# A change to a kernel

A Trainium2 kernel in raw Bass. Each change is traced through the code before it is run; then its result is given, and at the end why.

## The inputs

From the reference program:

~~~python
D_MODEL = 1024
BATCH = 1
SEQ = 512
DEPTH = 2
A_HEADS = 4
A_HEAD_DIM = 64
A_WIDTH = A_HEADS * 2 * A_HEAD_DIM
Q_BLOCK = 128
B_WIDTH = 512
B_GROUPS = 4
B_GROUP_DIM = B_WIDTH // B_GROUPS
B_CHUNK = 128
C_HEADS = 8
C_HEAD_DIM = 64
C_WIDTH = C_HEADS * C_HEAD_DIM
C_PATTERNS = ((128, 1), (512, 4), (2048, 16))
C_BLOCK = 128
N_BRANCH = 3
BRANCH_WIDTH = 512
IN_COLS = 4 * A_WIDTH + 3 * B_WIDTH + 4 * C_WIDTH + N_BRANCH * D_MODEL
ROPE_THETA = 500000.0
ROPE_FRAC = 4
EPS = 1e-6
HEAD_DIM = 64
GROUP_HEADS = 4
GROUP_WIDTH = GROUP_HEADS * HEAD_DIM
N_GROUPS = 4
MIX_WIDTH = N_GROUPS * GROUP_WIDTH
BLOCK = 128
NEG_INF = -1e30
FOX_H = GROUP_HEADS
FOX_BIAS_INIT = 3.0
MLA_H = GROUP_HEADS
MLA_Q_RANK = D_MODEL // 4
MLA_KV_RANK = D_MODEL // 8
MLA_NOPE = HEAD_DIM
MLA_ROPE = HEAD_DIM // 2
MLA_V = HEAD_DIM
ROPE_THETA_2 = 10000.0
SB_H = GROUP_HEADS
SWA_H = GROUP_HEADS
SWA_KV_H = 2
WINDOW = 128
D_FF = ((8 * D_MODEL + 767) // 768) * 256
ALPHA = (2.0 * DEPTH) ** 0.25
def setup_inputs(seed=0):
    out = dict(first_inputs(seed))
    for name, value in second_inputs(seed + 1).items():
        if name != "x":
            out[name + "_2"] = value
    return out
def setup_inputs(seed=0):
    import zlib
    import numpy as np
    out = dict(_drawn_inputs(seed))
    spreads = {}
    factors = {'lam_k1': 2.705,
     'lam_q2': 2.928,
     'subln_g': 3.949,
     'sgu_ln_g': 7.19,
     'sgu_ln_b': 8.0,
     'fox_b_f_2': 64.0,
     'mla_g_q_2': 8.0,
     'mla_g_kv_2': 7.242,
     'swa_sinks_2': 7.216,
     'mix_g_2': 5.257}
    for name, (base, spread) in spreads.items():
        noise = np.random.default_rng([zlib.crc32(name.encode()), seed]).standard_normal(out[name].shape)
        drawn = base * np.exp(spread * noise) if base else spread * noise
        out[name] = __import__('jax').numpy.asarray(drawn.astype(out[name].dtype))
    for name, factor in factors.items():
        out[name] = (out[name] * factor).astype(out[name].dtype)
    return out
~~~

## The kernel

This version passes the check below. Parts that the changes do not touch are left out, as marked.

~~~python
import math
from contextlib import ExitStack
import concourse.bass as bass
from concourse import mybir
F32 = mybir.dt.float32
F32R = mybir.dt.float32r
I32 = mybir.dt.int32
ALU = mybir.AluOpType
ACT = mybir.ActivationFunctionType
AX = mybir.AxisListType
DEPTH = 2
SEQ = 512
D = 1024
P = 128
NB = SEQ // P
# ... lines 16 to 47 left out
C_IDENT, C_ONES, C_NTRI, C_NONES, C_ROPE1, C_ROPE2, C_UPPER = (P * i for i in range(7))
C_SEL = 7 * P
C_INV = C_SEL + 4 * P
C_KEEP = C_INV + 8
# ... lines 52 to 68 left out
    def wait(self, value=None):
        self.eng.wait_ge(self.sem, self.n if value is None else value)
# ... lines 71 to 76 left out
TOTAL2 = {"unit_done": B2_UNITS, "tile_out0": MIX_TILES[0] + 22, "tile_out1": MIX_TILES[1] + 22,
# ... lines 78 to 80 left out
          "sb_ln": 16, "sb_sp": 16, "sb_cum": 16, "sb_sum": 12, "sb_prob": 16, "gate_ln": 1, "gate_ready": 1,
# ... lines 82 to 88 left out
def program(nc, x_in, pos_in, const_in, mask_in, swa_in, rope2_in, col_in, w_in, row1_in,
            row2_in, out):
    ctx = ExitStack()
    with ctx:
        base = nc.sbuf_base
        top = [(base + 31) // 32 * 32]
        addr = {}
        def sb(name, shape, dt=F32, at=None):
            size = 4
            for s in shape[1:]:
                size *= s
            offset = top[0] if at is None else at
            addr[name] = offset
            if at is None:
                top[0] += (size + 31) // 32 * 32
            return nc.alloc_sbuf_tensor_at(name, shape, dt, offset=offset)
        names = {}
        def sem(name):
            made = ctx.enter_context(nc.semaphore(name))
            names[made.num] = name
            return made
# ... lines 110 to 113 left out
        w_lo = [sb(f"w_lo{s}", [P, UNIT], F32R, at=addr[f"raw_w{s}"]) for s in range(RAW)]
        w_hi = [sb(f"w_hi{s}", [P, UNIT], F32R) for s in range(RAW)]
        act_hi = sb("act_hi", [P, 12, SEQ], F32R)
        act_lo = sb("act_lo", [P, 12, SEQ], F32R)
        const = sb("const", [P, C_KEEP])
        ident_r = sb("ident_r", [P, P], F32R)
        sbmask = sb("sbmask", [P, P])
        sbmask_r = sb("sbmask_r", [P, P], F32R, at=addr["sbmask"])
        causal = sb("causal", [P, SEQ])
        mult = sb("mult", [P, SEQ])
        swa = sb("swa", [P, 4, 2 * P])
        cos = sb("cos", [P, SEQ])
# ... lines 126 to 130 left out
        junk = sb("junk", [P, D], at=addr["ext0"])
# ... lines 132 to 136 left out
        prob = [sb(f"prob{i}", [P, SEQ]) for i in range(2)]
        pn = [sb(f"pn{i}", [P, SEQ]) for i in range(2)]
        pT = [sb(f"pT{i}", [P, SEQ]) for i in range(2)]
        sz = [sb(f"sz{i}", [P, SEQ]) for i in range(2)]
        z_t = sb("z_t", [P, SEQ])
        nrm = sb("nrm", [P, SEQ])
        rope_a = sb("rope_a", [P, SEQ])
        rope_b = sb("rope_b", [P, SEQ])
        ytmp = sb("ytmp", [P, SEQ])
        rot_t = [sb(f"rot_t{i}", [P, SEQ], at=addr["swa"] + 4 * SEQ * i) for i in range(2)]
        hn = [sb(f"hn{tb}", [P, D], at=shared + 4 * D * (tb % 2) + 16 * D * (tb // 2)) for tb in range(NB)]
        gain_row = sb("gain_row", [P, D], at=addr["z_t"])
        gain_diag = [sb("gain_diag0", [P, KD, P], at=addr["act_hi"]), sb("gain_diag1", [P, KD, P], at=addr["sz0"])]
        hn1 = [sb(f"hn1_{tb}", [P, D], at=addr["act_hi"] + 4 * D * tb) for tb in range(NB)]
        ln_row = sb("ln_row", [P, 2 * D], at=addr["pn0"])
        high = 10 * 4 * SEQ
        extra_at = [(addr["act_hi"] + high, addr["act_lo"] + high), (addr["act_lo"], addr["act_lo"] + 4 * UNIT),
                    (addr["vs0"], addr["vs0"] + 4 * UNIT)]
        extra_raw = [sb(f"extra_raw{i}", [P, UNIT], at=at[0]) for i, at in enumerate(extra_at)]
        extra_lo = [sb(f"extra_lo{i}", [P, UNIT], F32R, at=at[0]) for i, at in enumerate(extra_at)]
        extra_hi = [sb(f"extra_hi{i}", [P, UNIT], F32R, at=at[1]) for i, at in enumerate(extra_at)]
        mrg_hi = sb("mrg_hi", [P, KD, SEQ], F32R, at=shared)
        mrg_lo = sb("mrg_lo", [P, KD, SEQ], F32R, at=shared + KD * SEQ * 4)
        rowp_at = addr["rowp"]
# ... lines 161 to 163 left out
        cq_t = [sb(f"cq_t{i}", [P, SEQ], at=addr[name]) for i, name in enumerate(("mult", "vs0"))]
        qr_t = sb("qr_t", [P, SEQ], at=addr["act_hi"] + 11 * 4 * SEQ)
        ps = [ctx.enter_context(nc.psum_tensor(f"bank{i}", [P, SEQ], F32)) for i in range(8)]
        PT, S, T, R, O = ps[0:2], ps[2:4], ps[4:6], ps[6], ps[7]
        TOK = ps[2:6]
        sel_r = sb("sel_r", [P, 4 * P], F32R, at=addr["const"] + 4 * C_SEL)
        cum_r = sb("cum_r", [P, SEQ], F32R, at=addr["ext2"])
        ext_r = [sb(f"ext_r{i}", [P, SEQ], F32R, at=addr[f"ext{i}"]) for i in range(1, 4)]
        q_two = [[act_hi[:, 10 + m, :] for m in range(2)], [sb("q_two", [P, SEQ], F32R, at=addr["qs1"]), ext_r[0]]]
        k_two = [[act_lo[:, 10 + m, :] for m in range(2)], ext_r[1:3]]
        k_lo = [[sb(f"k_lo{2 * i + m}", [P, SEQ], F32R, at=at) for m, at in enumerate(pair)]
                for i, pair in enumerate(((addr["ks0"], addr["ks1"]), (addr["rope_b"], addr["const"] + 4 * C_SEL)))]
        q_lo = sb("q_lo", [P, SEQ], F32R, at=addr["qs0"])
        sq_tmp = rope_b
# ... lines 178 to 183 stand in the diff
        neg_ones = const[:, C_NONES:C_NONES + P]
        rope1 = const[:, C_ROPE1:C_ROPE1 + P]
        rot_sign = small[:, 10:11]
        rope2 = const[:, C_ROPE2:C_ROPE2 + P]
        raw_loaded = [sem(f"raw_loaded{s}") for s in range(RAW)]
        extra_loaded = [sem(f"extra_loaded{i}") for i in range(2)]
        x_loaded = [sem(f"x_loaded{tb}") for tb in range(NB)]
        ident_loaded = sem("ident_loaded")
        params_loaded = sem("params_loaded")
        cols_loaded = sem("cols_loaded")
# ... lines 194 to 250 left out
        sb_sp = sem("sb_sp")
        sb_cum = sem("sb_cum")
        sb_sum = sem("sb_sum")
# ... lines 254 to 276 left out
        TURN = {n: r for r, n in enumerate(RING)}
# ... lines 278 to 280 left out
        def stored_at(n):
            if n < first_unit(DEPTH):
                return n
            layer, unit = divmod(n - first_unit(DEPTH), B2_UNITS)
# ... lines 285 to 299 left out
        def entry_banks(e, tb):
            if e in ENTRY_FF:
                return ((R, S[0]), PT, (R, S[0]), T)[tb]
            return ((R, O), PT, (R, O), PT if e in ENTRY1 else S)[tb]
# ... lines 304 to 329 left out
        def entry_lo(dve, e, tb, halves=(0, 1)):
            for half in halves:
                dve.wait_ge(xt_hi, place(e, tb, half))
                nc.vector.tensor_tensor(block_of(h_lo, half, tb), by_k(entry_banks(e, tb)[half]),
                                        block_of(h_hi, half, tb).bitcast(F32), ALU.subtract).then_inc(xt_lo, 1)
# ... lines 335 to 365 left out
        def tile_part(pe, n, b, before, ks, kt=KD, mov=None, at=0, done=unit_done):
# ... lines 367 to 378 left out
        def tile_columns(pe, e, n, b, before, part):
# ... lines 380 to 386 left out
            for k in range(KD):
                if k % 4 == 0:
                    pe.wait_ge(xt_lo, 2 * NB * e + 4 * part + 3 + k // 4)
# ... lines 390 to 398 left out
        def tok_block(n, j, tb, kts, st_hi, st_lo, banks=TOK):
# ... lines 400 to 406 left out
        def tok_unit(pe, n0, j, units, kts, st_hi, st_lo, before, banks=TOK):
# ... lines 408 to 419 left out
        def tok_group_by_block(pe, n0, units, kts, st_hi, st_lo, before, operand, after, banks=TOK):
# ... lines 421 to 425 left out
        def tok_rest_by_block(pe, n0, units, kts, st_hi, st_lo, after, banks=TOK):
# ... lines 427 to 492 left out
        SWA, MLA, SB, FOX = range(4)
        KIND = (SWA, SWA, MLA, MLA, SB, SB, FOX, FOX)
        SOFTMAX = {0: 0, 1: 1, 2: 2, 3: 3, 6: 4, 7: 5}
        SB0 = KIND.index(SB)
# ... lines 497 to 503 left out
        for step in range(STEPS):
# ... lines 505 to 519 left out
        LATE = {0: "wv", 2: "cq", 4: "ckv", 7: "uv0", 10: "uv1", 11: "e1", 14: "sv0", 18: "sv1", 19: "e3",
# ... lines 521 to 536 left out
        DEST = {"wq0": wq_t[0], "wq1": wq_t[1], "wk": wk_t, "ckv": ckv_t, "cq0": cq_t[0], "cq1": cq_t[1],
# ... lines 538 to 557 left out
        def w_of(a, j):
            return 8 * (a - SB0) + 2 * j
        def banks(a, qb):
            if KIND[a] == SB:
                return (S, T)[qb % 2]
            return PT if a == N_ATT - 1 and qb % 2 == 0 else S
# ... lines 564 to 567 left out
        def softplus_at(j):
            return pn if j % 2 else (rope_a, ext[3])
        def sums_of(a, j):
            return 6 * (a - SB0) + 2 * j
# ... lines 572 to 576 left out
        def step_before(a, qb, steps=1):
# ... lines 578 to 581 left out
        def sync_program(sp):
# ... lines 583 to 599 left out
            sp.dma_start(const[:, 0:2 * P], const_in[:, 0:2 * P]).then_inc(ident_loaded, 16)
# ... lines 601 to 607 left out
            sp.dma_start(cos[:, :].bitcast(I32), pos_in.partition_broadcast(P)).then_inc(pos_loaded, 16)
            sp.dma_start(const[:, C_INV:C_KEEP], const_in[:, C_INV:C_KEEP]).then_inc(inv_loaded, 16)
            sp.dma_start(const[:, 2 * P:C_SEL], const_in[:, 2 * P:C_SEL]).then_inc(params_loaded, 16)
# ... lines 611 to 624 left out
            def place1(at, n):
                for f in range(N_ATT):
                    for which, tile in enumerate("qk"):
                        if head_unit(tile, f) == n:
                            sp.wait_ge(qk_ready, at(qk_ready, 2 * f + which + 1))
                            for m in range(2):
# ... lines 631 to 634 left out
                                if which:
                                    lo = k_lo[f % 2][m]
                                    sp.dma_start(lo[other, :].bitcast(F32), lo[own, :].bitcast(F32)).then_inc(qk_placed, 16)
# ... lines 638 to 657 left out
            for stage in range(2 * DEPTH):
                layer, n0 = stage % DEPTH, first_unit(stage)
                at = Counts(names, stage)
                for n in range(n0 if stage else RAW, first_unit(stage + 1)):
                    if n not in EXTRA:
                        load(n)
                    if stage < DEPTH:
# ... lines 665 to 670 left out
                        if n == n0 + PARAMS1:
# ... lines 672 to 674 left out
                            else:
                                sp.dma_start(const[:, C_SEL:C_INV], const_in[:, C_SEL:C_INV]).then_inc(sel_loaded, 16)
                                sp.dma_start(swa[:, :, :], swa_in.rearrange("p (h c) -> p h c", h=4)).then_inc(swa_loaded, 16)
                                sp.dma_start(gain_row[:, :], row2_in[0, 0, :, 0:D]).then_inc(final_loaded, 16)
                                sp.dma_start(cos[:, :], rope2_in[0, :, :]).then_inc(rope2_loaded, 16)
# ... lines 680 to 930 left out
        def scalar_block1(act, st, layer):
# ... lines 932 to 997 left out
            for g in range(4):
# ... lines 999 to 1005 left out
                if layer == 0 and g == 1:
                    act.wait_ge(angles_ready, 1)
                    nc.scalar.activation(sin[:, :], raw_t[0][:, :], ACT.Sin).then_inc(rope_ready, 1)
                    nc.scalar.activation(cos[:, :], raw_t[1][:, :], ACT.Sin).then_inc(rope_ready, 1)
# ... lines 1010 to 1044 left out
            def softmax_exp(a, qb, m):
                u, nk = 8 * a + 2 * qb + m, (qb + 1) * P
                act.wait_ge(max_ready, at(max_ready, u + 1))
                nc.scalar.activation(prob[m][:, 0:nk], prob[m][:, 0:nk], ACT.Exp, scale=-1.0,
# ... lines 1049 to 1145 left out
        def vector_block1(dve, st, layer):
            at, n0, e = Counts(names, layer), layer * B1_UNITS, ENTRY1[layer]
            def residual(tb, c=1):
                if layer:
                    tok_wait(dve, at(tok_ready, (NB - 1) * (c - 2)), tb, n0)
                    cols = slice(c * SEQ, (c + 1) * SEQ)
                    nc.vector.tensor_tensor(x[:, tb, cols], x[:, tb, cols], TOK[tb][:, :], ALU.add).then_inc(tok_out, 1)
            def lam_dots():
# ... lines 1154 to 1156 left out
                nc.vector.tensor_reduce(small[:, 4:6], ytmp[:, 0:2 * HD].rearrange("p (a d) -> p a d", a=2),
                                        AX.X, ALU.add).then_inc(lam_exp, 1)
            def rotation_angles():
# ... lines 1160 to 1162 left out
                st.wait(st(nc.vector.tensor_copy(sin[:, :], cos[:, :].bitcast(I32))))
                st.wait(st(nc.vector.tensor_scalar(sine, sin[:, :], const[:, C_INV:C_INV + 1], None, ALU.mult)))
                big = 1.5 * 2.0 ** 23
                st.wait(st(nc.vector.tensor_scalar(sin[:, :], sine, 1.0 / (2 * math.pi), big, ALU.mult, ALU.add)))
                st.wait(st(nc.vector.tensor_scalar(sin[:, :], sin[:, :], big, None, ALU.subtract)))
# ... lines 1168 to 1170 left out
                p3 = two_pi - p1 - p2
                for part in (p1, p2, p3):
                    st.wait(st(nc.vector.scalar_tensor_tensor(out=sine, in0=sin[:, :], scalar=-part, in1=sine,
                                                              op0=ALU.mult, op1=ALU.add)))
                st.wait(st(nc.vector.tensor_scalar(sine, sine, math.pi, -math.pi, ALU.min, ALU.max)))
                st.wait(st(nc.vector.tensor_scalar(cosine, sine, -1.0, None, ALU.mult)))
                st.wait(st(nc.vector.tensor_tensor(cosine, sine, cosine, ALU.max)))
                nc.vector.tensor_scalar(cosine, cosine, -1.0, math.pi / 2, ALU.mult, ALU.add).then_inc(angles_ready, 1)
                st(nc.vector.tensor_reduce(rot_sign, rope1, AX.X, ALU.add))
            def fixed_tables():
# ... lines 1181 to 1186 stand in the diff
                nc.vector.memset(ytmp[:, :], 0.0).then_inc(zeros_ready, 1)
                dve.wait_ge(ident_loaded, 16)
                gain_diagonal(dve, 0)
            if layer:
                dve.wait_ge(gain_ready, 2 * (layer + 1))
                rms_entry(dve, e, n0, residual)
            else:
                first_entry(dve, e, n0, lam_dots)
            for which in range(2):
                clear = nc.vector.memset(rot_t[which][:, :], 0.0)
# ... lines 1197 to 1200 left out
            st.wait(st(nc.vector.tensor_tensor(small[:, 8:9], small[:, 6:7], small[:, 7:8], ALU.subtract)))
            st(nc.vector.tensor_tensor(small[:, 8:9], small[:, 8:9], colp[:, P1_INIT:P1_INIT + 1], ALU.add))
# ... lines 1203 to 1207 left out
            upper = const[:, C_UPPER:C_UPPER + P].unsqueeze(1).to_broadcast([P, 4, P])
            st(nc.vector.tensor_tensor(sgw, sgw, upper, ALU.mult))
            for tb in range(NB):
# ... lines 1211 to 1213 left out
                nc.vector.tensor_scalar(ext[tb][:, :], ext[tb][:, :], small[:, 12 + tb:13 + tb], None, ALU.add) \
# ... lines 1215 to 1219 left out
            for tb in range(NB):
# ... lines 1221 to 1223 left out
                nc.vector.tensor_tensor(ext[tb][:, :], ext[tb][:, :], rowp[:, SEQ:2 * SEQ], ALU.add) \
                  .then_inc(vb_ready, 1)
            def split_y(i):
                st.wait(st(nc.vector.tensor_copy(act_hi[:, i, :], ytmp[:, :])))
                nc.vector.tensor_tensor(act_lo[:, i, :], ytmp[:, :], act_hi[:, i, :].bitcast(F32), ALU.subtract) \
                  .then_inc(y_ready, 1)
            for g in range(4):
                dve.wait_ge(z_ready, at(z_ready, g + 1))
                nc.vector.scalar_tensor_tensor(out=sz[1][:, :], in0=z_t[:, :], scalar=1.0, in1=PT[1][:, :],
                                               op0=ALU.add, op1=ALU.mult).then_inc(tile_out[1], 1)
# ... lines 1234 to 1240 left out
                nc.vector.tensor_tensor(rope_a[:, :].rearrange("p (c t) -> p c t", c=NB),
                                        R[:, :].rearrange("p (c t) -> p c t", c=NB), bias, ALU.add).then_inc(r_out, 1)
                dve.wait_ge(r_out, at(r_out, g + 1))
                dve.wait_ge(tile_out[0], at(tile_out[0], g + 1))
                st.wait(st(nc.vector.scalar_tensor_tensor(out=rope_a[:, :], in0=rope_a[:, :], scalar=0.5, in1=gelu_u[g % 2][:, :],
                                                          op0=ALU.mult, op1=ALU.mult)))
                dve.wait_ge(tile_out[1], at(tile_out[1], g + 1))
                st.wait(st(nc.vector.tensor_tensor(ytmp[:, :], rope_a[:, :], sz[1][:, :], ALU.mult)))
# ... lines 1249 to 1252 left out
            def rotate(tile, f):
# ... lines 1254 to 1260 left out
                st(nc.vector.tensor_tensor(rope_a[:, :], raw_t[which][:, :], cos[:, :], ALU.mult))
                st.wait(st(nc.vector.tensor_tensor(rot_t[which][:, :], rot_t[which][:, :], sin[:, :], ALU.mult)))
                st.wait(st(nc.vector.tensor_tensor(rope_a[:, :], rope_a[:, :], rot_t[which][:, :], ALU.add)))
                for m in range(2):
                    last = st(nc.vector.tensor_copy(two[m][:, :], rope_a[:, :]))
                st.wait(last)
                if which:
                    for m in range(2):
                        own = slice(HD * m, HD * m + HD)
                        last = nc.vector.tensor_tensor(k_lo[f % 2][m][own, :], rope_a[own, :], two[m][own, :].bitcast(F32),
                                                       ALU.subtract)
# ... lines 1272 to 1274 left out
                else:
                    nc.vector.tensor_tensor(q_lo[:, :], rope_a[:, :], two[0][:, :].bitcast(F32), ALU.subtract) \
                      .then_inc(qk_ready, 1)
            def row_max(a, qb, m):
# ... lines 1279 to 1282 left out
                masked_max(banks1(a, qb)[m][:, 0:nk], (causal if a < N_A else mult)[:, SEQ - nk:SEQ], prob[m][:, 0:nk],
                           small[:, 24 + 2 * qb + m:25 + 2 * qb + m]).then_inc(max_ready, 1)
            def silu_z(f):
                dve.wait_ge(z_ready, at(z_ready, 4 + f + 1))
                b = head_unit("z", f) % 2
                nc.vector.scalar_tensor_tensor(out=sz[f % 2][:, :], in0=z_t[:, :], scalar=1.0, in1=PT[b][:, :],
                                               op0=ALU.add, op1=ALU.mult).then_inc(tile_out[b], 1)
            def normalise(a, qb):
# ... lines 1291 to 1296 left out
                if a < N_A:
                    st.wait(st(nc.vector.tensor_scalar(small[:, 41:42], small[:, 41:42], small[:, 8:9], None, ALU.mult)))
                    st.wait(st(nc.vector.tensor_scalar(prob[1][:, 0:nk], prob[1][:, 0:nk], small[:, 41:42], None, ALU.mult)))
                    nc.vector.scalar_tensor_tensor(out=pn[0][:, 0:nk], in0=prob[0][:, 0:nk], scalar=small[:, 40:41],
                                                   in1=prob[1][:, 0:nk], op0=ALU.mult, op1=ALU.subtract) \
                      .then_inc(probs_normed, 1)
                else:
                    st.wait(st(nc.vector.tensor_scalar(pn[0][:, 0:nk], prob[0][:, 0:nk], small[:, 40:41], None, ALU.mult)))
                    nc.vector.tensor_scalar(pn[1][:, 0:nk], prob[1][:, 0:nk], small[:, 41:42], None, ALU.mult) \
                      .then_inc(probs_normed, 1)
            def split_squares(a):
                dve.wait_ge(sq_parts, at(sq_parts, a + 1))
                st.wait(st(nc.vector.tensor_copy(act_hi[:, 9, :], nrm[:, :])))
                nc.vector.tensor_tensor(sq_lo[:, :], nrm[:, :], act_hi[:, 9, :].bitcast(F32), ALU.subtract).then_inc(sq_ready, 1)
            def epilogue(a, finish=True):
                z = head_unit("z", a)
                dve.wait_ge(tile_out[z % 2], at(tile_out[z % 2], before1(z) + 1))
                if a < N_A:
                    dve.wait_ge(rs_ready, at(rs_ready, a + 1))
                    st.wait(st(nc.vector.tensor_tensor(rope_a[:, :], ext[0][:, :], nrm[:, :], ALU.mult)))
                    st.wait(st(nc.vector.scalar_tensor_tensor(out=ytmp[:, :], in0=rope_a[:, :], scalar=small[:, 9:10],
                                                              in1=sz[a % 2][:, :], op0=ALU.mult, op1=ALU.mult)))
                else:
                    dve.wait_ge(pv_done, at(pv_done, 4 * a + 4))
                    nc.vector.scalar_tensor_tensor(out=ytmp[:, :], in0=O[:, :], scalar=0.5, in1=sz[a % 2][:, :],
# ... lines 1322 to 1355 left out
            for mm in range(KD):
                if mm == 0 and layer + 1 < DEPTH:
                    gain_diagonal(dve, layer + 1)
                for i in range(3):
# ... lines 1360 to 1365 left out
                    if i:
                        st.wait(st(nc.vector.tensor_tensor(total, total, term, ALU.add)))
# ... lines 1368 to 1371 left out
                nc.vector.tensor_tensor(mrg_lo[:, mm, :], total, mrg_hi[:, mm, :].bitcast(F32), ALU.subtract).then_inc(merged, 1)
# ... lines 1373 to 1376 left out
            for tb in range(NB):
                tok_wait(dve, at(tok_ready, NB - 1), tb, n0 + B1_OUT + 4)
                nc.vector.tensor_tensor(x[:, tb, 0:SEQ], x[:, tb, 0:SEQ], TOK[tb][:, :], ALU.add).then_inc(tok_out, 1)
        def tensor_block2(pe, layer):
            at, n0, e, ff = Counts(names, DEPTH + layer), first_unit(DEPTH + layer), ENTRY2[layer], ENTRY_FF[layer]
            def part(name, ks):
                t, (n, pos), kt, mov = TILE[name], WHERE[name], B2_KT.get(name, KD), None
                if kt < KD:
                    pe.wait_ge(latent_ready, at(latent_ready, 3 if kt == 1 else 2))
                    i = 10 if kt == 1 else 8
                    mov = (act_hi[:, i:i + 2, :], act_lo[:, i:i + 2, :])
# ... lines 1388 to 1401 left out
            def sum_squares(name, squares):
                pe.wait_ge(sq_ready, at(sq_ready, SQUARES[name]))
                r_free(name)
                bank = S[1] if name == "e7" else R
# ... lines 1406 to 1419 left out
            def bank_wait(a, qb, m):
                if KIND[a] == SB:
                    w = w_of(a, qb)
                    if m:
                        return
                    if w == 0:
                        pe.wait_ge(max_ready, at(max_ready, u_of(SB0 - 1, NB - 1, 1) + 1))
                    elif w == 2:
                        pe.wait_ge(t_out, at(t_out, u_of(SB0 - 1, NB - 1, 1) + 1))
                    else:
                        pe.wait_ge(sb_prob, at(sb_prob, w - 2))
                elif (a, qb) == (SB0 + 2, 0):
                    pe.wait_ge(sb_prob, at(sb_prob, w_of(a - 1, NB - 1)))
# ... lines 1433 to 1438 left out
            def scores(a, qb):
# ... lines 1440 to 1444 left out
                S = banks(a, qb)
                for m in range(2):
                    bank_wait(a, qb, m)
                    rows = slice(HD * m, HD * m + HD)
                    last = nc.tensor.matmul(S[m][:, 0:nk], q[rows, block_q], k[rows, k0:k1], start=True, stop=(kind == SWA))
                    if kind == SWA:
                        last.then_inc(scores_ready, 1)
                for m in range(2):
                    h = head_of(a, m)
                    if kind == FOX:
                        nc.tensor.matmul(S[m][:, 0:nk], sel_r[:, h * P:(h + 1) * P], cum_r[:, 0:nk],
                                         start=False, stop=True).then_inc(scores_ready, 1)
                    elif stacked(a, qb):
                        if m == 0 and (qb == 0 or a % 2 == 0):
                            pe.wait_ge(stack_placed[a % 2], at(stack_placed[a % 2], (112, 96)[a % 2]))
                        nc.tensor.matmul(S[m][:, 0:nk], qr_two[2 * m + a % 2][0:STACK, block_q], kr_two[0:STACK, 0:nk],
                                         start=False, stop=True).then_inc(scores_ready, 1)
                    elif kind == MLA:
                        r0 = HD * m + 32 * (a % 2)
                        r = slice(r0, r0 + 32)
                        nc.tensor.matmul(S[m][:, 0:nk], qr_t[r, block_q], z_t[r, 0:nk], start=False, stop=True,
# ... lines 1466 to 1489 left out
            def sb_scores_of(a, j):
                lo = (NB - 1 - j) * P
                if j == 0:
                    operands_wait(a)
                bank_wait(a, j, 0)
                q, k, S = DEST[q_name(a)], DEST[k_name(a)], banks(a, j)
                for m in range(2):
                    rows = slice(HD * m, HD * m + HD)
                    nc.tensor.matmul(S[m][:, lo:SEQ], k[rows, lo:lo + P], q[rows, lo:SEQ], start=True, stop=False)
                for m in range(2):
                    nc.tensor.matmul(S[m][:, lo:lo + P], ident_r[:, :], sbmask_r[:, :], start=False, stop=True) \
                      .then_inc(sb_scores, 1)
            def sb_between(a, j):
# ... lines 1503 to 1513 stand in the diff
                kb, lo = NB - 1 - j, (NB - 1 - j) * P
                if j == 0:
                    v_wait(a)
                pe.wait_ge(sb_prob, at(sb_prob, w_of(a, j) + 2))
                for m in range(2):
                    rows = slice(HD * m, HD * m + HD)
                    last = nc.tensor.matmul(O[rows, lo:SEQ], vs[a % 2][:, kb, rows], sb_weights_at(j)[m][:, lo:SEQ],
                                            start=(j == 0), stop=(j == NB - 1), skip_group_check=True)
                last.then_inc(pv_done, 1)
            def step_scores(step):
                (sb_scores_of if is_sb(step) else scores)(*divmod(step, NB))
            def between(step):
                if is_sb(step):
                    sb_between(*divmod(step, NB))
                else:
                    probs_transpose(*divmod(step, NB), 0)
                    probs_transpose(*divmod(step, NB), 1)
            def weighted_v(step):
                (sb_pv if is_sb(step) else pv)(*divmod(step, NB))
            def fill(step, half):
                for name in dict.fromkeys(name for name, k in PARTS[step, half]):
                    part(name, [k for other, k in PARTS[step, half] if other == name])
            def late_work(name):
                if name == "cq":
                    sum_squares(name, sz[0])
# ... lines 1539 to 1544 left out
            def out_block(j, tb):
                return tok_block(n0 + B2_WO + j, j, tb, KD, act_hi, act_lo, WO_BANKS[0])
            first_tiles(pe, e, n0, (at(tile_out[0], 0), at(tile_out[1], 0)))
            part(FIRST[2], range(KD))
# ... lines 1549 to 1590 left out
            for tb in range(NB):
                if tb == NB - 1:
                    pe.wait_ge(r_out, at(r_out, R2["e7"] + 1))
                last = tok_block(n0 + B2_WO + 3, 0, tb, KD, act_hi, act_lo, WO_BANKS[1])
# ... lines 1595 to 1597 left out
            for tb in range(NB):
                last = tok_block(n0 + B2_WO + 4, 3, tb, KD, act_hi, act_lo, WO_BANKS[0])
# ... lines 1600 to 1603 left out
            tok_rest_by_block(pe, n0 + B2_WO + 4, 4, KD, act_hi, act_lo, after_mix, WO_BANKS[1])
# ... lines 1605 to 1607 left out
            for hf in range(2):
                units, tiles = n0 + B2_PART[hf], FF_PARTS[hf]
                for j in range(tiles):
                    done = [tiles_before + FF_FIRST[hf] + j for tiles_before in MIX_TILES]
                    if hf == 0 and j == 0:
                        first_tiles(pe, ff, units, (at(tile_out[0], done[0]), at(tile_out[1], done[1])))
                        continue
                    for t in range(2):
                        tile_part(pe, units + 2 * j + t, t, at(tile_out[t], done[t]), range(KD))
                for c in range(2):
                    g, args = 2 + 2 * hf + c, (tiles // 2, tiles, act_hi, act_lo)
# ... lines 1619 to 1624 left out
        def scalar_block2(act, st, layer):
# ... lines 1626 to 1665 left out
            def rstd(name, dst, width):
                act.wait_ge(r_ready, at(r_ready, R2[name] + 1))
                nc.scalar.activation(dst[:, :], (S[1] if name == "e7" else R)[:, :], ACT.Ln, scale=1.0 / width, bias=EPS).then_inc(r_out, 1)
# ... lines 1669 to 1697 left out
            def sb_softplus(a, j):
                lo, w = (NB - 1 - j) * P, w_of(a, j)
                for m in range(2):
                    el = prob[m][:, lo:SEQ]
                    act.wait_ge(sb_scores, at(sb_scores, w + m + 1))
                    if w == 0:
                        act.wait_ge(probs_normed, at(probs_normed, NB * SB0))
                    else:
                        act.wait_ge(sb_sp, at(sb_sp, w + m - 1))
                    st.wait(st(nc.scalar.activation(el, banks(a, j)[m][:, lo:SEQ], ACT.Abs)))
                    st.wait(st(nc.scalar.activation(el, el, ACT.Exp, scale=-1.0)))
                    nc.scalar.activation(el, el, ACT.Ln, bias=1.0).then_inc(sb_ln, 1)
            def sb_weights(a, j):
                lo, w = (NB - 1 - j) * P, w_of(a, j)
                for m in range(2):
                    act.wait_ge(sb_cum, at(sb_cum, w + m + 1))
# ... lines 1714 to 1797 left out
        def ln_entry(dve, st, e, i, n, residual):
            split_to(dve, n)
            dve.wait_ge(ln_rows_loaded, 16 * (i + 1))
            for tb in range(NB):
                residual(tb)
                gained = ln_gain(st, i, tb)
                if tb == NB - 1:
# ... lines 1805 to 1809 left out
                    continue
# ... lines 1811 to 1818 left out
        def residual_sum(dve, before, n_end, c, scale, tb, sums, banks=TOK):
# ... lines 1820 to 1822 left out
            nc.vector.scalar_tensor_tensor(out=x[:, tb, cols], in0=x[:, tb, cols], scalar=scale,
                                           in1=banks[tb][:, :], op0=ALU.mult, op1=ALU.add, **acc).then_inc(tok_out, 1)
        def centre(dve, done, tb):
            dve.wait_ge(tok_out, done)
            nc.vector.tensor_scalar(small[:, 52 + tb:53 + tb], small[:, 2 * tb:2 * tb + 1],
                                    small[:, 2 * tb + 1:2 * tb + 2], -1.0 / D, ALU.add, ALU.mult).then_inc(ln_centre, 1)
# ... lines 1829 to 1835 left out
        def vector_block2(dve, st, layer):
            at, n0, e, ff = Counts(names, DEPTH + layer), first_unit(DEPTH + layer), ENTRY2[layer], ENTRY_FF[layer]
            def last_out(tb):
                tok_wait(dve, at(tok_ready, -(NB - 1)), tb, n0)
                nc.vector.tensor_tensor(x[:, tb, SEQ:D], x[:, tb, SEQ:D], TOK[tb][:, :], ALU.add).then_inc(tok_out, 1)
# ... lines 1841 to 1846 left out
            if layer == 0:
                dve.wait_ge(sel_loaded, 16)
                st(nc.vector.tensor_copy(sel_r[:, :], const[:, C_SEL:C_SEL + 4 * P]))
                dve.wait_ge(rope2_loaded, 32)
                st.wait(st(nc.vector.tensor_reduce(rot_sign, rope2, AX.X, ALU.add)))
# ... lines 1852 to 1856 left out
            def row_max(a, qb, m):
# ... lines 1858 to 1863 left out
                if (a, qb) == (SB0 + 2, 0):
                    dve.wait_ge(sb_sp, at(sb_sp, TOTAL2["sb_sp"]))
                elif (a, qb) == (SB0 + 2, 1):
                    dve.wait_ge(sb_cum, at(sb_cum, TOTAL2["sb_cum"]))
                mask = swa[:, head_of(a, m), 2 * P - nk:2 * P] if KIND[a] == SWA else causal[:, SEQ - nk:SEQ]
                top_ = masked_max(banks(a, qb)[m][:, 0:nk], mask, probs_at(a, qb)[m][:, 0:nk], nm)
# ... lines 1870 to 1875 left out
            def normalise(a, qb):
# ... lines 1877 to 1881 left out
                if KIND[a] == SWA:
                    st.wait(st(nc.vector.tensor_tensor(l, l, small[:, 44:46], ALU.add)))
# ... lines 1884 to 1886 left out
                if (a, qb) == (SB0 + 2, 0):
                    dve.wait_ge(sb_cum, at(sb_cum, TOTAL2["sb_cum"]))
# ... lines 1889 to 1891 left out
            def rotate(name, buf, dst):
                dve.wait_ge(rot_loaded[buf], at(rot_loaded[buf], 128 if name == "qr" else 96))
                rot = rot2[name]
                st(nc.vector.tensor_tensor(rope_a[:, :], raw_t[buf][:, :], cos[:, :], ALU.mult))
                st.wait(st(nc.vector.tensor_tensor(rot[:, :], rot[:, :], sin[:, :], ALU.mult)))
                nc.vector.tensor_tensor(dst[:, :], rope_a[:, :], rot[:, :], ALU.add).then_inc(qk_ready, 1)
            def split_key():
# ... lines 1899 to 1901 left out
                nc.vector.tensor_tensor(kr_two[low, :], z_t[low, :], kr_two[low, :].bitcast(F32), ALU.subtract).then_inc(rope_split, 1)
            def split_query():
                st.wait(st(nc.vector.tensor_copy(qr_hi[:, :], qr_t[:, :])))
                nc.vector.tensor_tensor(qr_lo[:, :], qr_t[:, :], qr_hi[:, :].bitcast(F32), ALU.subtract).then_inc(rope_split, 1)
            def scaled_split(src, gain, rs, i, ready, count):
                st.wait(st(nc.vector.scalar_tensor_tensor(out=ytmp[:, :], in0=src[:, :], scalar=gain, in1=rs[:, :],
                                                          op0=ALU.mult, op1=ALU.mult)))
                st.wait(st(nc.vector.tensor_copy(act_hi[:, i, :], ytmp[:, :])))
                nc.vector.tensor_tensor(act_lo[:, i, :], ytmp[:, :], act_hi[:, i, :].bitcast(F32), ALU.subtract) \
                  .then_inc(ready, 1)
                dve.wait_ge(ready, at(ready, count))
            def query_latents(i):
                scaled_split(cq_t[i], colp[:, P2_GQ + i:P2_GQ + i + 1], sz[0], 8 + i, latent_ready, 1 + i)
# ... lines 1915 to 1917 left out
                scaled_split(OUT_AT[t], colp[:, P2_MIX + t:P2_MIX + t + 1], nrm, t, y_ready, t + 1)
            def gate_logits():
                t = TILE["kr"]
                dve.wait_ge(tile_out[t % 2], at(tile_out[t % 2], t // 2 + 1))
                nc.vector.tensor_scalar(sz[0][0:4, :], raw_t[0][0:4, :], colp[0:4, P2_BF:P2_BF + 1], -1.0,
                                        ALU.add, ALU.mult).then_inc(gate_in, 1)
            def gate_sums():
                dve.wait_ge(gate_ln, at(gate_ln, 1))
                y = sz[0][0:4, :]
                st.wait(st(nc.vector.scalar_tensor_tensor(out=y, in0=y, scalar=0.0, in1=sz[1][0:4, :],
# ... lines 1928 to 1934 stand in the diff
            def sb_softplus_sum(a, j):
                lo, w = (NB - 1 - j) * P, w_of(a, j)
                if w >= 4:
                    dve.wait_ge(sb_cum, at(sb_cum, w - 2))
                elif w == 2:
# ... lines 1940 to 1959 stand in the diff
            def add_and_split(name):
                dve.wait_ge(sq_parts, at(sq_parts, TWO_SQUARES[name]))
                st.wait(st(nc.vector.tensor_tensor(nrm[:, :], nrm[:, :], sq_tmp[:, :], ALU.add)))
                st.wait(st(nc.vector.tensor_copy(sq_hi[:, :], nrm[:, :])))
                nc.vector.tensor_tensor(sq_lo[:, :], nrm[:, :], sq_hi[:, :].bitcast(F32), ALU.subtract).then_inc(sq_ready, 1)
            def next_split(name):
                if DONE[name][0] is unit_done:
                    split_to(dve, n0 + WHERE[name][0] + 3)
            for name in FIRST:
                next_split(name)
            for step in range(STEPS):
                a, qb = divmod(step, NB)
                late, made = LATE.get(step, ""), LATE.get(step - 1, "")
                ended = ENDS.get((step - 1, 1), [])
                if "kr" in ended:
# ... lines 1975 to 1980 stand in the diff
                if LATE.get(step - 2) == "cq":
                    query_latents(1)
                for name in (*ENDS.get((step - 1, 0), []), *ended):
                    if step < TAIL:
                        next_split(name)
# ... lines 1986 to 1996 stand in the diff
                elif made == "ckv":
                    dve.wait_ge(rs_ready, at(rs_ready, SQUARES["ckv"]))
                    scaled_split(ckv_t, colp[:, P2_GKV:P2_GKV + 1], z_t, 10, latent_ready, 3)
                if ROTATE2.get(step - 1) == "kr":
                    rotate("kr", 0, z_t)
                elif ROTATE2.get(step - 1) == "qr":
                    rotate("qr", 1, qr_t)
                for tile, steps in ((0, 1), (1, 2)):
                    squared = LATE.get(step - steps, "")
                    if squared in ("e1", "e3"):
# ... lines 2007 to 2010 left out
                if not is_sb(step) and made != "cq":
# ... lines 2012 to 2017 left out
                if late == "cq":
                    add_squares("cq", *sz)
# ... lines 2020 to 2042 left out
            for hf in range(2):
# ... lines 2044 to 2046 left out
                for j in range(tiles):
# ... lines 2048 to 2051 left out
                    st.wait(st(nc.vector.tensor_copy(act_hi[:, j, :], ytmp[:, :])))
                    nc.vector.tensor_tensor(act_lo[:, j, :], ytmp[:, :], act_hi[:, j, :].bitcast(F32), ALU.subtract) \
# ... lines 2054 to 2120 left out
def _block1_units(np, w_in, w_branch, w_out):
# ... lines 2122 to 2130 left out
    stream = [part for m in range(KD) for i in range(3)
              for part in (_t_unit(np, cols(5632 + D * i + P * m)), _t_unit(np, w_branch[i][:, P * m:P * m + P])[:, :UNIT // 2])]
# ... lines 2133 to 2177 left out
    for at, width, half in ((C_ROPE1, HD, HD // 8), (C_ROPE2, 32, 16)):
# ... lines 2179 to 2251 left out
~~~

## The check

Each version is built for the chip and then run in the instruction-level simulator with its race detector on. The run must end, and the outputs must be finite and agree with the reference within bounds. A version can fail by a data race, a semaphore race, a deadlock, NaN or inf, wrong values, a read of memory that it has not written, or a refusal by the build. The simulator fills memory that was never written with NaN and refuses most reads of bytes that still belong to an earlier tile. The race detector takes semaphore waits and drains, with what follows from them, as order. Queue order serves between TensorE's matmuls and transposes, except in the row-tile case below; on another engine it does not order a compute instruction's write after an earlier compute instruction's read, whatever the distance. It also counts as data races, when nothing orders them, two engines on one PSUM bank and 32-partition quadrant, reads included; two matmuls from different row tiles of one tiling mode into one bank and quadrant; and two Pool instructions in which different Q7 cores both read or both write the same 16 partitions, the cores being counted from each operand's start partition. A wait on an engine's compute instruction covers its earlier compute instructions. Most reads of SBUF or PSUM bytes last written under another tensor's name are refused, padding included.

## Change 1, to the kernel above

~~~diff
--- before.py
+++ after.py
@@ -178,6 +178,11 @@
         sq_hi = sb("sq_hi", [P, SEQ], F32R, at=addr["rope_b"])
         sq_lo = sb("sq_lo", [P, SEQ], F32R, at=addr["nrm"])
         ones_r = sb("ones_r", [P, P], F32R, at=addr["const"] + 4 * C_ONES)
+        tri_r = sb("tri_r", [P, 2 * P], F32R, at=addr["const"] + 4 * C_NTRI)
+        neg_tri_r, neg_ones_r = tri_r[:, 0:P], tri_r[:, P:2 * P]
+        sp_low = [sb(f"sp_low{i}", [P, SEQ], F32R, at=addr[name]) for i, name in enumerate(("rope_a", "ext3", "pn0", "pn1"))]
+        sp_high = [act_hi[:, 4 + i, :] for i in range(4)]
+        sum_high, sum_low = [act_lo[:, 4 + m, :] for m in range(2)], [act_lo[:, 6 + m, :] for m in range(2)]
         ident = const[:, C_IDENT:C_IDENT + P]
         ones = const[:, C_ONES:C_ONES + P]
         neg_tri = const[:, C_NTRI:C_NTRI + P]
@@ -1181,6 +1186,7 @@
                 st(nc.vector.tensor_copy(ident_r[:, :], ident))
                 st.wait(st(nc.vector.memset(causal[:, 0:SEQ - P], 0.0)))
                 st(nc.vector.tensor_copy(ones_r[:, :], ones))
+                st(nc.vector.tensor_copy(tri_r[:, :], const[:, C_NTRI:C_NTRI + 2 * P]))
                 dve.wait_ge(masks_loaded, 48)
                 st(nc.vector.tensor_copy(sbmask_r[:, :], sbmask[:, :]))
             if layer == 0:
@@ -1503,11 +1509,16 @@
                 lo, w, S = (NB - 1 - j) * P, w_of(a, j), banks(a, j)
                 for m in range(2):
                     pe.wait_ge(sb_sp, at(sb_sp, w + m + 1))
-                    last = nc.tensor.matmul(S[m][:, lo:SEQ], neg_tri, softplus_at(j)[m][:, lo:SEQ], start=False, stop=True,
-                                            skip_group_check=True)
-                    if j:
-                        pe.wait_ge(sb_sum, at(sb_sum, sums_of(a, j - 1) + m + 1))
-                        last = nc.tensor.matmul(S[m][:, lo + P:SEQ], neg_ones, sz[m][:, lo + P:SEQ],
+                    if j == 0:
+                        nc.tensor.matmul(S[m][:, lo:SEQ], neg_tri_r.bitcast(F32), softplus_at(j)[m][:, lo:SEQ], start=False, stop=True,
+                                         skip_group_check=True).then_inc(sb_cum, 1)
+                        continue
+                    i = 2 * (j % 2) + m
+                    for part in (sp_high[i], sp_low[i]):
+                        nc.tensor.matmul(S[m][:, lo:SEQ], neg_tri_r, part[:, lo:SEQ], start=False, stop=True, skip_group_check=True)
+                    pe.wait_ge(sb_sum, at(sb_sum, sums_of(a, j - 1) + m + 1))
+                    for part in (sum_high[m], sum_low[m]):
+                        last = nc.tensor.matmul(S[m][:, lo + P:SEQ], neg_ones_r, part[:, lo + P:SEQ],
                                                 start=False, stop=True, skip_group_check=True)
                     last.then_inc(sb_cum, 1)
             def sb_pv(a, j):
@@ -1928,7 +1939,7 @@
                                                           op0=ALU.max, op1=ALU.add)))
                 cum = sz[1][0:4, :]
                 st.wait(st(nc.vector.tensor_tensor_scan(cum, y, y, 0.0, ALU.add, ALU.bypass)))
-                st.wait(st(nc.vector.tensor_scalar(cum_r[:, :], const[:, C_NTRI:C_NTRI + SEQ], 0.0, None, ALU.mult)))
+                st.wait(st(nc.vector.tensor_scalar(cum_r[:, :], cos[:, :], 0.0, None, ALU.mult)))
                 st.wait(st(nc.vector.tensor_copy(cum_r[0:4, :], cum)))
                 nc.vector.tensor_tensor(cum_r[32:36, :], cum, cum_r[0:4, :].bitcast(F32), ALU.subtract) \
                   .then_inc(gate_ready, 1)
@@ -1940,20 +1951,46 @@
                     dve.wait_ge(t_ready, at(t_ready, u_of(SB0 - 1, NB - 1, 1) + 1))
                 for m in range(2):
                     dve.wait_ge(sb_ln, at(sb_ln, w + m + 1))
-                    nc.vector.scalar_tensor_tensor(out=softplus_at(j)[m][:, lo:SEQ], in0=banks(a, j)[m][:, lo:SEQ], scalar=0.0,
-                                                   in1=prob[m][:, lo:SEQ], op0=ALU.max, op1=ALU.add).then_inc(sb_sp, 1)
-            def sb_clear():
+                    made = nc.vector.scalar_tensor_tensor(out=softplus_at(j)[m][:, lo:SEQ], in0=banks(a, j)[m][:, lo:SEQ],
+                                                          scalar=0.0, in1=prob[m][:, lo:SEQ], op0=ALU.max, op1=ALU.add)
+                    if j:
+                        softplus_step[m] = st(made)
+                    else:
+                        made.then_inc(sb_sp, 1)
+            def sb_first_sum(a):
+                lo, w = (NB - 1) * P, w_of(a, 0)
                 for m in range(2):
-                    st(nc.vector.memset(sz[m][:, :], 0.0))
-                st.wait()
-            def sb_add(a, j):
-                lo, w = (NB - 1 - j) * P, w_of(a, j)
+                    st(nc.vector.memset(sz[m][:, 0:lo], 0.0))
+                    dve.wait_ge(sb_sp, at(sb_sp, w + m + 1))
+                    sum_step[m] = st(nc.vector.tensor_copy(sz[m][:, lo:SEQ], softplus_at(0)[m][:, lo:SEQ]))
+            def sb_high(j):
+                lo = (NB - 1 - j) * P
                 for m in range(2):
-                    dve.wait_ge(sb_sp, at(sb_sp, w + m + 1))
+                    st.wait(softplus_step[m])
+                    high_step[m] = st(nc.vector.tensor_copy(sp_high[2 * (j % 2) + m][:, lo:SEQ], softplus_at(j)[m][:, lo:SEQ]))
+            def sb_split_sum(a, j):
+                lo, w = (NB - j) * P, w_of(a, j - 1)
+                for m in range(2):
+                    st.wait(sum_step[m])
                     dve.wait_ge(sb_cum, at(sb_cum, w + m + 1))
-                    nc.vector.tensor_tensor(sz[m][:, lo:SEQ], sz[m][:, lo:SEQ], softplus_at(j)[m][:, lo:SEQ], ALU.add) \
-                      .then_inc(sb_sum, 1)
-                dve.wait_ge(sb_sum, at(sb_sum, sums_of(a, j) + 2))
+                    sum_step[m] = st(nc.vector.tensor_copy(sum_high[m][:, lo:SEQ], sz[m][:, lo:SEQ]))
+                for m in range(2):
+                    st.wait(sum_step[m])
+                    nc.vector.tensor_tensor(sum_low[m][:, lo:SEQ], sz[m][:, lo:SEQ], sum_high[m][:, lo:SEQ].bitcast(F32),
+                                            ALU.subtract).then_inc(sb_sum, 1)
+            def sb_add_and_low(a, j):
+                lo = (NB - 1 - j) * P
+                for m in range(2):
+                    source = softplus_at(j)[m][:, lo:SEQ]
+                    if j < NB - 1:
+                        dve.wait_ge(sb_sum, at(sb_sum, sums_of(a, j - 1) + m + 1))
+                        sum_step[m] = st(nc.vector.tensor_tensor(sz[m][:, lo:SEQ], sz[m][:, lo:SEQ], source, ALU.add))
+                        st.wait(sum_step[m])
+                    st.wait(high_step[m])
+                    i = 2 * (j % 2) + m
+                    nc.vector.tensor_tensor(sp_low[i][:, lo:SEQ], source, sp_high[i][:, lo:SEQ].bitcast(F32), ALU.subtract) \
+                      .then_inc(sb_sp, 1)
+            softplus_step, high_step, sum_step = [0, 0], [0, 0], [0, 0]
             def add_squares(name, a, b):
                 dve.wait_ge(sq_parts, at(sq_parts, TWO_SQUARES[name]))
                 nc.vector.tensor_tensor(a[:, :], a[:, :], b[:, :], ALU.add).then_inc(sq_ready, 1)
@@ -1975,6 +2012,8 @@
                     gate_logits()
                 if is_sb(step):
                     sb_softplus_sum(a, qb)
+                    if qb:
+                        sb_high(qb)
                 elif step <= TAIL:
                     row_max(a, qb, 0)
                     row_max(a, qb, 1)
@@ -1986,11 +2025,10 @@
                 if made == "cq":
                     normalise(a, qb)
                 if is_sb(step) and qb == 0:
-                    if a > SB0:
-                        dve.wait_ge(sb_cum, at(sb_cum, w_of(a, 0)))
-                    sb_clear()
+                    sb_first_sum(a)
                 elif is_sb(step):
-                    sb_add(*divmod(step - 1, NB))
+                    sb_split_sum(a, qb)
+                    sb_add_and_low(a, qb)
                 if made == "cq":
                     dve.wait_ge(rs_ready, at(rs_ready, SQUARES["cq"]))
                     query_latents(0)
~~~

### Trace

1. The diff, hunk by hunk.
- Hunk 1: new names. `tri_r` [128, 256] F32R over `const` columns 256 to 511 (`C_NTRI` = 256, `C_NONES` = 384). `sp_low[0..3]` F32R over `rope_a`, `ext3`, `pn0`, `pn1`. `sp_high` is `act_hi` slots 4 to 7, `sum_high` is `act_lo` slots 4 and 5, `sum_low` is `act_lo` slots 6 and 7. All are aliases, so SBUF does not grow.
- Hunk 2: `fixed_tables` copies `const[:, 256:512]` into `tri_r`.
- Hunk 3: `sb_between` uses one fp32 matmul for j = 0 and four F32R matmuls otherwise; semaphores `sb_sp`, `sb_sum`, `sb_cum`; banks S and T.
- Hunk 4: the zeroing of `cum_r` reads `cos` and no longer `const`.
- Hunk 5: `sb_clear` and `sb_add` give way to four new functions; `sb_sp` moves for j > 0.
- Hunks 6 and 7: the call sites in the step loop.

2. The copy into `tri_r`. Is its source loaded? `const[:, 0:2 * P]` arrives on `ident_loaded`; columns 256 to 895 arrive by `sp.dma_start(const[:, 2 * P:C_SEL], ...).then_inc(params_loaded, 16)`. The two copies already in `fixed_tables` read `ident` (columns 0 to 127) and `ones` (128 to 255), both from the first DMA. The new copy reads and writes bytes of the second DMA. Of the DMA semaphores, the printed body of `fixed_tables` waits on `masks_loaded` only, and after the copy. The order therefore depends on where `fixed_tables` is called. That call, and lines 1154 to 1162 and 1197 to 1207 where VectorE may wait on `params_loaded`, are left out. VectorE does read this DMA's bytes elsewhere in block 1 (`rope1`, `upper`), so such a wait exists somewhere; its place against the call is not printed. The Trainium skill, "DMA: Bandwidth & Descriptors", states that only the full completion count shows that a DMA's data has landed, so `ident_loaded` covers nothing here. The question stays open.

3. Names over columns 256 to 511. After the copy these bytes belong to `tri_r`. The printed readers under `const` were `neg_tri` and `neg_ones` in `sb_between` and the zeroing in `gate_sums`; hunks 3 and 4 move all three. The copy does not reach `rope1` at column 512. TensorE reads `tri_r` in block 2 after `pe.wait_ge(sb_sp, ...)`, a wait on a later VectorE instruction, which covers the copy.

4. `cum_r` from `cos`. Shape [128, 512] matches. For block 2 `cos` is written by the DMA from `rope2_in`, and VectorE has passed `dve.wait_ge(rope2_loaded, 32)` at layer 0. A finite table times 0.0 gives zeros, under the right name.

5. Counts per head pair a: `sb_sp` gets 2 at j = 0 from the softplus and 2 at each j = 1, 2, 3 from `sp_low`: 8, so 16 a layer. `sb_cum` gets 2 per j: 16. `sb_sum` gets 2 at j = 1, 2, 3: 6, so 12. All agree with `TOTAL2`, and at step j the `sb_sum` values are `sums_of(a, j - 1) + m + 1`, the ones waited for.

6. The steps for a = 4 (w = 0, 2, 4, 6; lo = 384, 256, 128, 0).
- j = 0: softplus into `rope_a`, `ext[3]` [384:512], `sb_sp` 1, 2. `sb_first_sum` zeroes `sz[m][0:384]`, waits `sb_sp` ≥ 1, 2, copies [384:512].
- j = 1: softplus into `pn` [256:512]; `sb_high` waits `softplus_step` and fills slots 6, 7. `sb_split_sum` has lo = 384, waits `sum_step` and `sb_cum` ≥ 1, 2, gives `sb_sum` 1, 2. TensorE reads `lo + P` = 384 onward: the same columns.
- `sb_add_and_low` waits `sb_sum` ≥ 1, 2 before it rewrites `sz` [256:512], which orders the write after the `sum_low` read. The read of zeroed columns 256 to 383 is covered by the wait on the later copy. `sp_low` overwrites `source` only after `st.wait(sum_step[m])` and `st.wait(high_step[m])`, its two readers.
- j = 2: split over [256:512] after `sb_cum` ≥ 3, 4, which ends TensorE's reads of `sum_high` and `sum_low` from j = 1.
- j = 3: split over [128:512] after `sb_cum` ≥ 5, 6; no add; `sb_sp` 7, 8.
The sums are softplus of steps 0 to j − 1, as before, and high plus low restores each value.

7. Reuse of the softplus buffers under two names. At j = 2 VectorE writes `rope_a` [128:512] after `sb_cum` ≥ 2 (w − 2), which covers TensorE's j = 0 reads; VectorE's own copy of it was waited for at j = 1. At j = 3 `sb_cum` ≥ 4 frees `pn` and slots 6, 7. At a = 5, j = 0 (w = 8) `sb_cum` ≥ 6 frees `sp_low[0..1]`; at w = 10, ≥ 8 frees `sp_low[2..3]`. Each read range under the F32 name was just written under that name by the softplus. Later users: `rotate` writes `rope_a` whole before reading it; `normalise` at (6, 0) writes `pn` after `sb_cum` ≥ 16. Whether `sb_weights_at` or `probs_at` share these bytes is defined in lines left out; their columns would be written before being read.

8. Waits that went with the removed blocks. `dve.wait_ge(sb_cum, w_of(a, 0))` guarded `sz` against TensorE, which no longer reads `sz` in the SB steps. Is the memset at a = 5 ordered after VectorE's last read of `sz`, the `sum_low` subtract at j = 3 (`sb_sum` 5, 6), which VectorE does not wait for directly? At w = 8 it waits `sb_ln` ≥ 9, 10. ScalarE produces those after `act.wait_ge(sb_sp, w + m - 1)` = 7, 8, the `sp_low` instructions issued after the subtract. That chain closes it, since both waits precede the memsets. The same ScalarE wait still protects `prob`: `sb_sp` now fires later than the read of `prob`.

9. Deadlock? At step j VectorE needs `sb_cum` of j − 1, which needs `sb_sp` and `sb_sum` made in step j − 1. The old `sb_add` held the same `sb_cum` wait at the same place. ScalarE's softplus for j waits `sb_sp` of j − 1, also made a step earlier. No cycle appears. The Trainium skill, "PSUM — Partial Sum Buffer", warns about two engines on one bank: TensorE writes `S[m]` after `sb_sp`, later than VectorE's read, and ScalarE's read precedes `sb_ln`.

10. Slots 4 to 7 of `act_hi` and `act_lo`. The mixed outputs land in slot t by `scaled_split(OUT_AT[t], ..., t, ...)`. In the steps the printed late names are `e1` and `e3`, which point to slots 0 to 3; slots 8 to 11 hold latents and `qr_t`. The first new write is at step 17. Last is step 23. The output of the SB pair cannot be complete before step 23, so slots 4 to 7 are written afterwards, by VectorE that has waited `sb_cum` ≥ 16 in `row_max` and `normalise`. The life of `extra_raw[1]` over `act_lo` is in lines left out.

11. Operands. F32R pairs are written by VectorE copies and subtracts as F32R; free sizes 128 to 512 fit one bank; `neg_tri_r.bitcast(F32)` pairs with an F32 moving operand.

12. Weighing. Counts, ranges, names and same-engine orders in the SB steps close. The riskiest new access is the copy into `tri_r`, whose wait on `params_loaded` is not printed; second is the memset of `sz`, closed by `act.wait_ge(sb_sp, at(sb_sp, w + m - 1))`. No printed line shows a certain fault, so a pass is forecast, with a race or unwritten read at that copy as the main risk.

Verdict before the run: it passes the check (chance of passing: 62 in 100).

### Result

The version passed the check. It also gave the right result on a Trainium2 chip.

## Why change 1 passed

A near version read memory that it had not written, or went out of bounds:

~~~text
RuntimeError: Attempt to read data for sbuf tensor const_66 (id: 23) accessed memory that's potentially conflicting with
  - tri_r_150 (line 104, 
~~~

From that version to this one:

~~~diff
--- before.py
+++ after.py
@@ -1511,5 +1511,5 @@
                     pe.wait_ge(sb_sp, at(sb_sp, w + m + 1))
                     if j == 0:
-                        nc.tensor.matmul(S[m][:, lo:SEQ], neg_tri, softplus_at(j)[m][:, lo:SEQ], start=False, stop=True,
+                        nc.tensor.matmul(S[m][:, lo:SEQ], neg_tri_r.bitcast(F32), softplus_at(j)[m][:, lo:SEQ], start=False, stop=True,
                                          skip_group_check=True).then_inc(sb_cum, 1)
                         continue
@@ -1940,5 +1940,5 @@
                 cum = sz[1][0:4, :]
                 st.wait(st(nc.vector.tensor_tensor_scan(cum, y, y, 0.0, ALU.add, ALU.bypass)))
-                st.wait(st(nc.vector.tensor_scalar(cum_r[:, :], const[:, C_NTRI:C_NTRI + SEQ], 0.0, None, ALU.mult)))
+                st.wait(st(nc.vector.tensor_scalar(cum_r[:, :], cos[:, :], 0.0, None, ALU.mult)))
                 st.wait(st(nc.vector.tensor_copy(cum_r[0:4, :], cum)))
                 nc.vector.tensor_tensor(cum_r[32:36, :], cum, cum_r[0:4, :].bitcast(F32), ALU.subtract) \
~~~

The fragile place is the name that owns `const` columns 256 to 511. The check's rule decides it: most reads of bytes last written under another tensor's name are refused. `tri_r` sits at `addr["const"] + 4 * C_NTRI`, and `fixed_tables` writes it by `tensor_copy(tri_r[:, :], const[:, C_NTRI:C_NTRI + 2 * P])`. From then on those 256 columns belong to `tri_r`.

The near version kept two later reads under `const`. The j = 0 matmul used `neg_tri`, columns 256 to 383. The zeroing in `gate_sums` read `const[:, C_NTRI:C_NTRI + SEQ]`, columns 256 to 767. The message names the pair of tensors, a read of `const_66` conflicting with `tri_r_150`, but not the instruction, and no run of either move alone is shown. In the original kernel the same reads were sound because nothing rewrote those bytes after the `params_loaded` DMA.

This version reads `neg_tri_r.bitcast(F32)` in the matmul and zeroes `cum_r` from `cos[:, :]`, which the `rope2_in` DMA writes under its own name and VectorE has waited for by `dve.wait_ge(rope2_loaded, 32)`.

Both differing lines address bytes that hold finite values either way, and the matmul reads the same bytes under both names, so the near version's refusal is likely bookkeeping of the checker; no run of that version on a chip is shown.

The trace in hindsight. One count is off: step 2 speaks of two copies already in `fixed_tables`, and there is a third, into `sbmask_r`, which does not read `const` and does not bear on the result. Step 3 decided it: it listed the readers of columns 256 to 511 under `const` and found them moved by the `sb_between` and `gate_sums` edits; step 4 closed the new read of `cos`. Step 2 left open the order of the `tri_r` copy after `params_loaded`; the pass under the race detector settles that an order exists in the left-out lines. Step 7 (`sb_weights_at`, `probs_at`) and step 10 (slots 4 to 7, inferred from `e1` and `e3`, and `extra_raw[1]`) rested on left-out lines; the pass settles both. Step 12 ranked the DMA wait as riskiest, while the near version broke on the name.

To carry over. When a change adds an alias over part of a tensor and writes through it, list every later read of those columns under the old name, including reads used only as a source to multiply by 0.0, and check that each has moved to the new name or to other bytes, or that the columns it reads are written again under the old name first.
